# A change to a kernel

A Trainium2 kernel in Tile for eight cores. Each change is traced through the code before it is run; then its result is given, and at the end why.

## The inputs

From the reference program:

~~~python
D_MODEL = 1024
BATCH = 1
SEQ = 512
DEPTH = 1
CHUNK = 64
GMLP_BLOCK = 128
GMLP_GROUPS = 8
GMLP_WIDTH = D_MODEL
GMLP_GROUP_WIDTH = GMLP_WIDTH // GMLP_GROUPS
HEAD_DIM = 64
N_HEADS = D_MODEL // HEAD_DIM
N_KV_HEADS = 4
WINDOW = 128
WINDOW_CHUNKS = WINDOW // CHUNK
ATTN_WIDTH = N_HEADS * HEAD_DIM
KV_WIDTH = N_KV_HEADS * HEAD_DIM
IN_SPLITS = (GMLP_WIDTH, GMLP_WIDTH, ATTN_WIDTH, KV_WIDTH, KV_WIDTH, D_MODEL, D_MODEL)
IN_WIDTH = sum(IN_SPLITS)
N_GROUPS = 4
EXPERTS_PER_GROUP = 8
N_EXPERTS = N_GROUPS * EXPERTS_PER_GROUP
TOP_K = 2
D_EXPERT = D_MODEL // 2
EPS = 1e-6
NEG_INF = -1e30
kernel_name = "hybrid_gmlp_swa_hmoe_block"
_drawn_inputs = setup_float32
def setup_float32(seed: int = 0) -> dict:
    key = jax.random.key(0)
    ks = jax.random.split(key, 24)
    f32 = jnp.float32
    L = DEPTH
    def nrm(k, shape, scale):
        return jax.random.normal(k, shape, f32) * scale
    return {
        "x": nrm(ks[0], (BATCH, SEQ, D_MODEL), 1.0),
        "norm_mix_g": 1.0 + nrm(ks[1], (L, D_MODEL), 0.02),
        "w_in": nrm(ks[2], (L, D_MODEL, IN_WIDTH), D_MODEL ** -0.5),
        "gate_bias": nrm(ks[3], (L, 2 * D_MODEL), 0.1),
        "gmlp_ln_g": 1.0 + nrm(ks[4], (L, GMLP_WIDTH), 0.02),
        "gmlp_ln_b": nrm(ks[5], (L, GMLP_WIDTH), 0.02),
        "gmlp_w_s": nrm(ks[6], (L, GMLP_GROUPS, GMLP_BLOCK, GMLP_BLOCK), 0.5 * GMLP_BLOCK ** -0.5),
        "gmlp_b_s": 1.0 + nrm(ks[7], (L, GMLP_GROUPS, GMLP_BLOCK), 0.1),
        "attn_sinks": nrm(ks[8], (L, N_HEADS), 0.5),
        "w_branch_a": nrm(ks[9], (L, GMLP_WIDTH, D_MODEL), GMLP_WIDTH ** -0.5),
        "w_branch_b": nrm(ks[10], (L, ATTN_WIDTH, D_MODEL), ATTN_WIDTH ** -0.5),
        "w_out": nrm(ks[11], (L, D_MODEL, D_MODEL), D_MODEL ** -0.5),
        "norm_ffn_g": 1.0 + nrm(ks[12], (L, D_MODEL), 0.02),
        "w_router_group": nrm(ks[13], (L, D_MODEL, N_GROUPS), D_MODEL ** -0.5),
        "b_router_group": nrm(ks[14], (L, N_GROUPS), 0.01),
        "w_router_expert": nrm(ks[15], (L, D_MODEL, N_EXPERTS), D_MODEL ** -0.5),
        "b_router_expert": nrm(ks[16], (L, N_EXPERTS), 0.01),
        "w_gate": nrm(ks[17], (L, N_EXPERTS, D_MODEL, D_EXPERT), D_MODEL ** -0.5),
        "w_up": nrm(ks[18], (L, N_EXPERTS, D_MODEL, D_EXPERT), D_MODEL ** -0.5),
        "w_down": nrm(ks[19], (L, N_EXPERTS, D_EXPERT, D_MODEL), D_EXPERT ** -0.5),
        "norm_final_g": 1.0 + nrm(ks[20], (D_MODEL,), 0.02),
    }
def setup_float32(seed=0):
    import zlib
    import numpy as np
    out = dict(_drawn_inputs(seed))
    spreads = {}
    factors = {'gmlp_ln_g': 3.913,
     'gmlp_ln_b': 4.912,
     'attn_sinks': 3.509,
     'b_router_group': 4.166,
     'b_router_expert': 3.314,
     'norm_final_g': 2.95}
    for name, (base, spread) in spreads.items():
        noise = np.random.default_rng([zlib.crc32(name.encode()), seed]).standard_normal(out[name].shape)
        drawn = base * np.exp(spread * noise) if base else spread * noise
        out[name] = __import__('jax').numpy.asarray(drawn.astype(out[name].dtype))
    for name, factor in factors.items():
        out[name] = (out[name] * factor).astype(out[name].dtype)
    return out
def setup_inputs():
    return {k: jnp.asarray(v).astype(jnp.bfloat16) for k, v in setup_float32(0).items()}
~~~

## The kernel

This version passes the check below.

~~~python
import numpy as np
import ml_dtypes
from concourse import mybir
import concourse.bass as bass
BF = mybir.dt.bfloat16
F32 = mybir.dt.float32
ACT = mybir.ActivationFunctionType
OP = mybir.AluOpType
AX = mybir.AxisListType
EPS = 1e-6
NEG = -1e30
CAP = 64
def input_shard_spec():
    E = ("core_a", "core_b", "hbm")
    C = ("core_a", "core_b")
    return {
        "gmlp_ln_g": (None, C),
        "gmlp_ln_b": (None, C),
        "gmlp_w_s": (None, C, None, None),
        "gmlp_b_s": (None, C, None),
        "attn_sinks": (None, C),
        "w_branch_a": (None, None, C),
        "w_branch_b": (None, None, C),
        "w_gate": (None, E, None, None),
        "w_up": (None, E, None, None),
        "w_down": (None, E, None, None),
    }
def _const_bf():
    p = np.arange(128)
    ident = np.eye(128)
    ltri = ((p[:, None] % 64) < (p[None, :] % 64)) * 1.0
    comb = ((p[:, None] % 64) == (p[None, :] % 64)) * 1.0
    ones = np.ones((128, 128))
    iota = np.broadcast_to(np.arange(1, CAP + 1), (128, CAP))
    return np.concatenate([ident, ltri, comb, ones, iota], 1).astype(ml_dtypes.bfloat16)
def _dist():
    i = np.arange(128)[:, None]
    j = np.arange(192)[None, :]
    dist = np.abs(i + 64 - j).astype(np.float32)
    valid = np.where(i < 64, j < 128, j >= 64)
    d = np.where(valid, dist, 1e32)
    def perm(t, h):
        return np.concatenate([t[:, 64:], t[:, :64]][::1 - 2 * h], 1)
    return np.stack([perm(d, h) for h in range(2)], 1).astype(ml_dtypes.bfloat16)
def _first():
    return np.stack([np.full((1, 64), NEG), np.zeros((1, 64))]).astype(ml_dtypes.bfloat16)
def _slopes():
    return -np.power(2.0, -8.0 * (np.arange(16) + 1) / 16).astype(np.float32).reshape(4, 4)
WINDOWS = {"start": 2, "a": 2, "b": 3, "m": 4, "c": 99}
def kernel(tc, ins, outs):
    nc = tc.nc
    G = [list(range(8))]
    cbf_d = nc.inline_tensor(_const_bf(), name="const_bf")
    dist_d = nc.inline_tensor(_dist(), name="dist_tab")
    first_d = nc.inline_tensor(_first(), name="first_tab")
    slope_d = nc.inline_tensor(_slopes(), name="slope_tab")
    V, S, P, T = nc.vector, nc.scalar, nc.gpsimd, nc.tensor
    dma = nc.sync.dma_start
    pid = nc.sync.partition_id()
    bit = nc.sync.snap(pid % 2)
    cg = nc.sync.snap(pid // 2)
    w_in = ins["w_in"]
    DEP = mybir.DependencyInfo(mybir.DependencyClass.Sync, mybir.DependencyReason.DATA)
    ORD = mybir.DependencyInfo(mybir.DependencyClass.NoSync, mybir.DependencyReason.DATA)
    with tc.sbuf_pool(name="sb", bufs=1) as sb, tc.psum_pool(name="ps", bufs=8) as psp:
        def tl(name, shape, dt=BF, tag=None, bufs=None):
            kw = {}
            if tag:
                kw["tag"] = tag
            if bufs:
                kw["bufs"] = bufs
            return sb.tile(shape, dt, name=name, **kw)
        def bank(name, shape=(128, 512), dt=F32):
            return psp.tile(list(shape), dt, name=name, tag="bank")
        with tc.high_priority():
            pidv = nc.vector.partition_id()
            bitv = nc.vector.snap(pidv % 2)
            offv = [nc.vector.snap((1 - bitv) * 128), nc.vector.snap(bitv * 256)]
            pidt = nc.tensor.partition_id()
            offt = [nc.tensor.snap((1 - pidt % 2) * 128), nc.tensor.snap((pidt % 2) * 256)]
        st_all = tl("st_all", [128, 8, 12], F32)
        a_all = tl("a_all", [128, 8, 256])
        b_all = tl("b_all", [128, 8, 256])
        m_all = tl("m_all", [128, 8, 64])
        hn_all = tl("hn_all", [128, 8, 512])
        c_all = tl("c_all", [128, 8, 4], F32)
        y_all = [a_all, b_all]
        ho = hn_all[:].rearrange("p (j r) (u f) -> p j r u f", j=2, u=2)
        o_all = [ho[:, j].rearrange("p r u f -> p (r u) f") for j in range(2)]
        shared = dict(st=st_all, a=a_all, b=b_all, m=m_all, hn=hn_all, c=c_all,
                      y0=y_all[0], y1=y_all[1], o0=o_all[0], o1=o_all[1])
        bufs = [st_all, a_all, b_all, m_all, hn_all, c_all]
        wz = tl("wz", [128, 512])
        V.memset(wz[:], 0.0)
        wj = tl("wj", [128, 8], F32)
        warm = bank("warm")
        wd = tl("wd", [128, 2])
        for i in range(2):
            V.tensor_copy(wd[:, i:i + 1], wz[:, bass.ds(offv[i], 1)])
            T.matmul(warm[:, 0:128], wz[:, 0:128], wz[:, bass.ds(offt[i], 128)], start=True, stop=True)
        V.tensor_copy(wd[:, 0:1], wz[:, bass.ds(bitv, 1)])
        def warm_pe(n):
            for _ in range(n):
                T.matmul(warm[:], wz[:, 0:128], wz[:], start=True, stop=True)
        x_sb = tl("x_sb", [128, 3, 1024], tag="t8a")
        xw = ins["x"][0]
        adma = nc.scalar.dma_start
        cbf = tl("cbf", [128, 512 + CAP])
        dd = tl("dd", [128, 2, 192])
        sm = tl("sm", [8, 128])
        sm2 = tl("sm2", [8, 128])
        adma(out=cbf[:], in_=cbf_d[:, :])
        adma(out=dd[:], in_=dist_d[:, :, :])
        adma(out=sm[:], in_=ins["norm_mix_g"][0].rearrange("(k p) -> k p", p=128))
        S.activation(wj[:], wz[:, 0:8], ACT.Gelu)
        for b in range(2):
            dma(out=x_sb[:, 1 + b, :], in_=xw[bass.ds(bit * 256 + b * 128, 128), :])
        ident = cbf[:, 0:128]
        ltri = cbf[:, 128:256]
        comb = cbf[:, 256:384]
        ones = cbf[:, 384:512]
        iota = cbf[:, 512:512 + CAP]
        def wcols(t, off, n):
            return dma(out=t, in_=w_in[0, :, bass.ds(off, n)].rearrange("(k p) n -> p k n", p=128))
        wv = tl("wv", [128, 8, 320], tag="t5")
        wqu = tl("wqu", [128, 2, 8, 256], tag="t8d")
        wq, wu = wqu[:, 0], wqu[:, 1]
        wk = tl("wk", [128, 8, 128])
        wgg = tl("wgg", [128, 2, 8, 256], tag="t8e")
        wcols(wv[:, :, 0:256], cg * 256 + 1024, 256)
        dma(out=x_sb[:, 0, :], in_=xw[bass.ds((2 - bit) * 128, 128), :])
        wcols(wk[:, :, 0:64], cg * 64 + 3072, 64)
        wcols(wq, cg * 256 + 2048, 256)
        wcols(wu, cg * 256, 256)
        fm = tl("fm", [1, 64])
        dma(out=fm[:], in_=first_d[bass.ds(bit, 1)].rearrange("o p j -> (o p) j"))
        sk = tl("sk", [128, 4])
        dma(out=sk[:], in_=ins["attn_sinks"][0].partition_broadcast(128))
        nsl = tl("nsl", [128, 4], F32)
        dma(out=nsl[:], in_=slope_d[bass.ds(cg, 1)].rearrange("o h -> (o h)").partition_broadcast(128))
        wcols(wv[:, :, 256:320], cg * 64 + 3328, 64)
        ws = tl("ws", [128, 2, 128])
        dma(out=ws[:], in_=ins["gmlp_w_s"][0].rearrange("g i j -> i g j"))
        bs = tl("bs", [128, 2, 128])
        dma(out=bs[:], in_=ins["gmlp_b_s"][0].partition_broadcast(128))
        gbv = ins["gate_bias"][0].rearrange("(r p) -> r p", p=128)
        dma(out=sm2[0:2, :], in_=gbv[bass.ds(cg * 2, 2), :])
        dma(out=sm2[2:4, :], in_=gbv[bass.ds(cg * 2 + 8, 2), :])
        dma(out=sm2[4:6, :], in_=ins["gmlp_ln_g"][0].rearrange("(r p) -> r p", p=128))
        dma(out=sm2[6:8, :], in_=ins["gmlp_ln_b"][0].rearrange("(r p) -> r p", p=128))
        wcols(wgg[:, 0], cg * 256 + 3584, 256)
        wcols(wgg[:, 1], cg * 256 + 4608, 256)
        wa = tl("wa", [128, 8, 256])
        wb = tl("wb", [128, 8, 256])
        dma(out=wa[:], in_=ins["w_branch_a"][0].rearrange("(k p) n -> p k n", p=128))
        lastw = dma(out=wb[:], in_=ins["w_branch_b"][0].rearrange("(k p) n -> p k n", p=128))
        wo = tl("wo", [128, 8, 1024], tag="t16")
        wor = ins["w_out"][0].rearrange("(k p) n -> p k n", p=128)
        pieces = [(wo[:, 2 * i:2 * i + 2, :], wor[:, 2 * i:2 * i + 2, :]) for i in range(4)]
        wge, wue = [], []
        for e in range(4):
            for nm, lst in (("w_gate", wge), ("w_up", wue)):
                t = tl(f"{nm}{e}", [128, 8, 512])
                src = ins[nm][0, e].rearrange("(k p) n -> p k n", p=128)
                pieces += [(t[:, 4 * i:4 * i + 4, :], src[:, 4 * i:4 * i + 4, :]) for i in range(2)]
                lst.append(t)
        state = {"next": 0, "last": lastw}
        def release(point, after=None):
            n = WINDOWS[point]
            for i in range(n):
                if state["next"] >= len(pieces):
                    return
                dst, src = pieces[state["next"]]
                state["next"] += 1
                d = dma(out=dst, in_=src)
                tc.add_manual_dep(d.ins, state["last"].ins.name, ORD, reason="weights in order")
                if i == 0 and after is not None:
                    tc.add_manual_dep(d.ins, after.ins.name, DEP, reason="keep the queues free for an exchange")
                state["last"] = d
        release("start")
        xo = tl("xo", [128, 512])
        gf = tl("gf", [128, 512])
        gl = tl("gl", [128, 512])
        def half(t, hf):
            return t.rearrange("(j u f) -> u j f", j=2, u=2)[hf]
        for hf in range(2):
            hp_ = slice(hf * 64, hf * 64 + 64)
            for j in range(2):
                c0 = j * 512 + hf * 256
                dma(out=xo[hp_, j * 256:j * 256 + 256], in_=xw.rearrange("(p r) d -> r p d", r=8)[bass.ds(pid, 1), :, c0:c0 + 256].rearrange("o p d -> (o p) d"))
            dma(out=gf[hp_, :].rearrange("p (j f) -> p j f", j=2), in_=half(ins["norm_ffn_g"][0], hf).partition_broadcast(64))
            dma(out=gl[hp_, :].rearrange("p (j f) -> p j f", j=2), in_=half(ins["norm_final_g"], hf).partition_broadcast(64))
        wr = tl("wr", [128, 2, 4, 36])
        wrg = tl("wrg", [128, 2, 16])
        wre = tl("wre", [128, 2, 128])
        for a in range(2):
            for t, nm in ((wrg, "w_router_group"), (wre, "w_router_expert")):
                dma(out=t[a * 64:a * 64 + 64], in_=ins[nm][0, a * 512:a * 512 + 512].rearrange("(h p j) n -> p h (j n)", h=2, j=4))
        P.tensor_copy(wr[:, :, :, 0:4], wrg[:].rearrange("p h (j n) -> p h j n", j=4))
        P.tensor_copy(wr[:, :, :, 4:36], wre[:].rearrange("p h (j n) -> p h j n", j=4))
        br = tl("br", [128, 36])
        dma(out=br[:, 0:4], in_=ins["b_router_group"][0].partition_broadcast(128))
        dma(out=br[:, 4:36], in_=ins["b_router_expert"][0].partition_broadcast(128))
        def add_down():
            wd01 = tl("wd01", [128, 2, 4, 1024], tag="t16")
            wd2 = tl("wd2", [128, 4, 1024], tag="t8a")
            wd3 = tl("wd3", [128, 4, 1024], tag="t8e")
            wde = [wd01[:, 0], wd01[:, 1], wd2[:], wd3[:]]
            for j in range(2):
                for e in (2, 3, 0, 1):
                    src = ins["w_down"][0, e].rearrange("(k p) n -> p k n", p=128)
                    pieces.append((wde[e][:, :, j * 512:j * 512 + 512], src[:, :, j * 512:j * 512 + 512]))
            return wde
        nh = tl("nh", [128, 4], F32)
        P.memset(nh[:], -0.5)
        def rsqrt(out, in_, scale, n=1):
            t = tl(out.name + "_t", [128, n], F32)
            V.tensor_scalar(t[:], in_, scale, EPS, OP.mult, OP.add)
            P.tensor_tensor(out[:], t[:], nh[:, 0:n], OP.pow)
        ms = tc.manual_schedule(engines={mybir.EngineType.PE, mybir.EngineType.Activation, mybir.EngineType.DVE, mybir.EngineType.Pool})
        with ms, tc.collective(replica_groups=G, shared_outs=[t[:] for t in bufs], sems=len(shared)) as cc:
            sems = dict(zip(shared, cc.sems))
            def bcast(key, src, **kw):
                inc = cc.remote_dma_broadcast_einops(shared[key][:], src, remote_sem=sems[key], **kw)
                cc.wait_inc(sems[key], inc, acquire=[shared[key][:]])
                return cc.last_trigger
            A2A = dict(rearrange="R p S f -> S p R f")
            AG = dict(repeat="R p f -> S p R f")
            smt_ps = bank("smt_ps", [128, 8], BF)
            T.transpose(smt_ps[:], sm[:], ident[0:8, 0:8])
            gmix = tl("gmix", [128, 8], F32)
            V.tensor_copy(gmix[:], smt_ps[:])
            combf = tl("combf", [128, 128], F32)
            P.tensor_copy(combf[:], comb)
            ss = tl("ss", [128, 3], F32)
            rx = [tl(f"rx{b}", [128, 1], F32) for b in range(3)]
            drh = tl("drh", [128, 3, 128])
            drl = tl("drl", [128, 3, 128])
            xT = tl("xT", [128, 8, 384])
            def warm_on(t, n):
                f = t[:]
                while len(f.shape) > 2:
                    f = f.rearrange("p a b -> p (a b)") if len(f.shape) == 3 else f.rearrange("p a b c -> p (a b c)")
                for _ in range(n):
                    T.matmul(warm[:], wz[:, 0:128], f, start=True, stop=True)
            def transpose_in(b):
                sq = tl(f"sq{b}", [128, 1024], tag="sq", bufs=1)
                S.activation(sq[:], x_sb[:, b, :], ACT.Square, accum_out=ss[:, b:b + 1])
                tp = bank(f"xt_ps{b}", [128, 8, 128], BF)
                for k in range(8):
                    T.transpose(tp[:, k, :], x_sb[:, b, k * 128:(k + 1) * 128], ident)
                return tp
            def transpose_out(b, tp):
                V.tensor_tensor(xT[:, :, b * 128:(b + 1) * 128], tp[:],
                                gmix[:].unsqueeze(2).to_broadcast([128, 8, 128]), OP.mult)
            def diag_r(b):
                V.tensor_scalar(drh[:, b, :], ident, rx[b][:], None, OP.mult)
                V.scalar_tensor_tensor(drl[:, b, :], ident, rx[b][:], drh[:, b, :], OP.mult, OP.subtract)
            warm_pe(4)
            tps = [transpose_in(b) for b in (1, 2)]
            transpose_out(1, tps[0])
            rsqrt(rx[1], ss[:, 1:2], 1.0 / 1024)
            transpose_out(2, tps[1])
            rsqrt(rx[2], ss[:, 2:3], 1.0 / 1024)
            v_sb = tl("v_sb", [128, 2, 256])
            va_sb = tl("va_sb", [128, 3, 64])
            st = tl("st", [128, 12], F32)
            vps = []
            for b in range(2):
                vp = bank(f"v_ps{b}", [128, 256])
                vps.append(vp)
                for k in range(8):
                    T.matmul(vp[:], xT[:, k, (b + 1) * 128:(b + 2) * 128], wv[:, k, 0:256], start=(k == 0), stop=(k == 7))
            tp0 = transpose_in(0)
            for b in range(2):
                S.activation(v_sb[:, b, :], vps[b][:], ACT.Gelu, scale=rx[b + 1][:])
            V.tensor_copy(wk[:, :, 64:128], wk[:, :, 0:64])
            diag_r(1)
            rsqrt(rx[0], ss[:, 0:1], 1.0 / 1024)
            diag_r(2)
            for b in range(2):
                V.bn_stats(st[:, b * 6:b * 6 + 6], v_sb[:, b, :])
            bcast("st", st[:], **AG)
            transpose_out(0, tp0)
            diag_r(0)
            def proj(w, name, rhs):
                pp = bank(name, [128, 2, 256])
                for c in range(2):
                    for k in range(8):
                        T.matmul(pp[:, c, :], w[:, k, c * 128:(c + 1) * 128], rhs(k), start=(k == 0), stop=(k == 7))
                return pp
            kT = tl("kT", [128, 320])
            qT = tl("qT", [128, 2, 256])
            uT = tl("uT", [128, 2, 256])
            qp = proj(wq, "q_ps", lambda k: xT[:, k, 128:384])
            rb_ps = bank("rb_ps", [128, 384])
            T.matmul(rb_ps[:], ones, drh[:].rearrange("p b t -> p (b t)"), start=True, stop=False)
            T.matmul(rb_ps[:], ones, drl[:].rearrange("p b t -> p (b t)"), start=False, stop=True)
            rB = tl("rB", [128, 384], F32)
            S.copy(rB[:], rb_ps[:])
            rB2 = rB[:, 128:384].unsqueeze(1).to_broadcast([128, 2, 256])
            nsink = tl("nsink", [128, 8], F32)
            V.tensor_scalar(nsink[:].rearrange("p (h b) -> p h b", h=4), sk[:].unsqueeze(2).to_broadcast([128, 4, 2]), -1.0, None, OP.mult)
            tbb = tl("tbb", [128, 2, 4, 192], tag="t6")
            tbh, tbl = tbb[:, 0], tbb[:, 1]
            for n in range(2):
                V.tensor_scalar(tbh[:, n], dd[:, n % 2], nsl[:, n:n + 1], None, OP.mult)
                V.scalar_tensor_tensor(tbl[:, n], dd[:, n % 2], nsl[:, n:n + 1], tbh[:, n], OP.mult, OP.subtract)
            for n in range(2, 4):
                tf = tl(f"tf{n}", [128, 192], F32, tag="tf", bufs=1)
                P.tensor_scalar(tf[:], dd[:, n % 2], nsl[:, n:n + 1], None, OP.mult)
                P.tensor_copy(tbh[:, n], tf[:])
                P.tensor_tensor(tbl[:, n], tf[:], tbh[:, n], OP.subtract)
            kp = bank("k_ps", [128, 320])
            for k in range(8):
                T.matmul(kp[:], wk[:, k, :], xT[:, k, 64:384], start=(k == 0), stop=(k == 7))
            vap = bank("va_ps", [128, 3, 64])
            for b in range(3):
                for k in range(8):
                    T.matmul(vap[:, b, :], xT[:, k, b * 128:(b + 1) * 128], wv[:, k, 256:320], start=(k == 0), stop=(k == 7))
            smt2_ps = bank("smt2_ps", [128, 8], BF)
            T.transpose(smt2_ps[:], sm2[:], ident[0:8, 0:8])
            wsT_ps = bank("wsT_ps", [128, 2, 128], BF)
            for g in range(2):
                T.transpose(wsT_ps[:, g, :], ws[:, g, :], ident)
            up = proj(wu, "u_ps", lambda k: xT[:, k, 128:384])
            V.scalar_tensor_tensor(qT[:], qp[:], 0.125, rB2, OP.mult, OP.mult)
            V.tensor_tensor(kT[:], kp[:], rB[:, 64:384], OP.mult)
            for b in range(3):
                V.tensor_scalar(va_sb[:, b, :], vap[:, b, :], rx[b][:], None, OP.mult)
            smt = tl("smt", [128, 8], F32)
            V.tensor_copy(smt[:], smt2_ps[:])
            gbh = tl("gbh", [128, 4], F32)
            V.tensor_scalar(gbh[:], smt[:, 0:4], 0.5, None, OP.mult)
            wsT = tl("wsT", [128, 2, 128])
            V.tensor_copy(wsT[:], wsT_ps[:])
            V.memset(wsT[64:128, :, 0:64], 0.0)
            va2_ps = bank("va2_ps", [64, 2, 64])
            T.matmul(va2_ps[:], ident[64:128, 64:128], va_sb[64:128, 0:2, :], start=True, stop=True)
            va2 = tl("va2", [64, 2, 64])
            rs_ps = bank("rs_ps", [128, 2, 128])
            T.matmul(rs_ps[:], ones, wsT[:], start=True, stop=True)
            stx = tl("stx", [128, 4, 12], F32)
            V.tensor_copy(stx[:], st_all[:].rearrange("p (c s) f -> p s c f", s=2)[:, bass.ds(bitv, 1)].rearrange("p o c f -> p (o c) f"))
            mv = tl("mv", [128, 2, 2], F32)
            for b in range(2):
                V.bn_aggr(mv[:, b, :], stx[:, :, b * 6:b * 6 + 6])
            rv = tl("rv", [128, 2], F32)
            rsqrt(rv, mv[:, :, 1], 1.0, 2)
            uf = tl("uf", [128, 2, 256], F32, tag="t2", bufs=2)
            V.tensor_tensor(uf[:], up[:], rB2, OP.mult)
            S.activation(uT[:], uf[:], ACT.Gelu)
            vn = tl("vn", [128, 2, 256])
            for b in range(2):
                V.tensor_scalar(vn[:, b, :], v_sb[:, b, :], mv[:, b, 0:1], rv[:, b:b + 1], OP.subtract, OP.mult)
            V.tensor_copy(va2[:], va2_ps[:])
            ebias = tl("ebias", [128, 2, 128], F32)
            for g in range(2):
                V.scalar_tensor_tensor(ebias[:, g, :], rs_ps[:, g, :], smt[:, 6 + g:7 + g], bs[:, g, :], OP.mult, OP.add)
            sp = [[None, None], [None, None]]
            pr = tl("pr", [128, 2, 2, 384])
            mx = tl("mx", [128, 8], F32)
            nmx = tl("nmx", [128, 8], F32)
            es = tl("es", [128, 8], F32)
            den = tl("den", [128, 8], F32)
            rden = tl("rden", [128, 8], F32)
            def scores(c):
                for h in range(2):
                    s_ = bank(f"s_ps{c}{h}", [128, 2, 192])
                    sp[c][h] = s_
                    for t in (tbh, tbl):
                        T.matmul(s_[:], ident, t[:, 2 * c + h].unsqueeze(1).to_broadcast([128, 2, 192]), start=(t is tbh), stop=False)
                    f0 = 128 if h == 0 else 0
                    T.matmul(s_[:, 0, f0:f0 + 64], ones[0:1, :], fm[:], start=False, stop=False)
                for b in range(2):
                    for part in range(2):
                        for h in range(2):
                            hs = slice(h * 64, h * 64 + 64)
                            m0, p0 = (0, 128) if h == 0 else (64, 0)
                            q_ = qT[hs, c, b * 128:(b + 1) * 128]
                            if part == 0:
                                T.matmul(sp[c][h][:, b, m0:m0 + 128], q_, kT[hs, b * 128 + 64:b * 128 + 192], start=False, stop=False)
                            else:
                                T.matmul(sp[c][h][:, b, p0:p0 + 64], q_, kT[hs, b * 128:b * 128 + 64], start=False, stop=(b == 1))
            def row_max(c):
                for h in range(2):
                    n = c * 4 + h * 2
                    V.tensor_reduce(mx[:, n:n + 2], sp[c][h][:], AX.X, OP.max)
                    V.scalar_tensor_tensor(nmx[:, n:n + 2], mx[:, n:n + 2], -1.0, nsink[:, n:n + 2], OP.mult, OP.min)
                V.tensor_tensor(es[:, c * 4:c * 4 + 4], nmx[:, c * 4:c * 4 + 4], nsink[:, c * 4:c * 4 + 4], OP.subtract)
            def exps(c):
                n = c * 4
                for h in range(2):
                    for b in range(2):
                        i = n + h * 2 + b
                        S.activation(pr[:, c, b, h * 192:h * 192 + 192], sp[c][h][:, b, :], ACT.Exp,
                                     bias=nmx[:, i:i + 1], accum_out=den[:, i:i + 1])
                S.activation(es[:, n:n + 4], es[:, n:n + 4], ACT.Exp)
            def normalize(c):
                n = c * 4
                V.tensor_tensor(den[:, n:n + 4], den[:, n:n + 4], es[:, n:n + 4], OP.add)
                V.reciprocal(rden[:, n:n + 4], den[:, n:n + 4])
                for b in range(2):
                    for h in range(2):
                        i = n + h * 2 + b
                        pv = pr[:, c, b, h * 192:h * 192 + 192]
                        V.tensor_scalar(pv, pv, rden[:, i:i + 1], None, OP.mult)
            att = [bank("att_ps0", [128, 256]), None]
            pts = {}
            def values_t(c):
                for b in range(2):
                    ptp = bank(f"pt_ps{c}{b}", [128, 3, 128], BF)
                    for i in range(3):
                        T.transpose(ptp[:, i, :], pr[:, c, b, i * 128:(i + 1) * 128], ident)
                    pt = tl(f"pt{c}{b}", [128, 3, 128], tag="pt", bufs=4)
                    (V.tensor_copy if b == 0 else S.copy)(pt[:], ptp[:])
                    pts[c, b] = pt
            def values(c):
                for b in range(2):
                    for h in range(2):
                        o = att[c][h * 64:h * 64 + 64, b * 128:(b + 1) * 128]
                        T.matmul(o, va_sb[:, b + 1, :], pts[c, b][:, 2 * h, :], start=True, stop=False)
                        lp_ = va2[:, b, :] if h == 0 else va_sb[64:128, b, :]
                        T.matmul(o, lp_, pts[c, b][h * 64:h * 64 + 64, 1, :], start=False, stop=True)
            scores(0)
            sv = bank("sv_ps", [128, 2, 2, 128])
            for b in range(2):
                for g in range(2):
                    T.matmul(sv[:, g, b, :], vn[:, b, g * 128:(g + 1) * 128], wsT[:, g, :], start=True, stop=True)
            scores(1)
            row_max(0)
            exps(0)
            svs = tl("svs", [128, 2, 2, 128], F32, tag="t2", bufs=2)
            a_src = tl("a_src", [128, 4, 2, 2, 128], tag="t5")
            for g in range(2):
                V.scalar_tensor_tensor(svs[:, g], sv[:, g], smt[:, 4 + g:5 + g],
                                       ebias[:, g, :].unsqueeze(1).to_broadcast([128, 2, 128]), OP.mult, OP.add)
            row_max(1)
            exps(1)
            normalize(0)
            tg = [tl(f"tg{i}", [128, 2, 256], F32) for i in range(2)]
            gps = [None, None]
            def gate(i, c):
                if c == 0:
                    gps[i] = bank(f"g_ps{i}", [128, 2, 256])
                for b in range(2):
                    for k in range(8):
                        T.matmul(gps[i][:, c, b * 128:(b + 1) * 128], wgg[:, i, k, c * 128:(c + 1) * 128],
                                 xT[:, k, bass.ds(offt[b], 128)], start=(k == 0), stop=(k == 7))
            def gate_act(i):
                V.tensor_tensor(tg[i][:], gps[i][:], rBG[:].rearrange("p b t -> p (b t)").unsqueeze(1).to_broadcast([128, 2, 256]), OP.mult)
                for c in range(2):
                    S.activation(tg[i][:, c], tg[i][:, c], ACT.Tanh, bias=gbh[:, 2 * i + c:2 * i + c + 1], scale=0.5)
            rBG = tl("rBG", [128, 2, 128], F32)
            gate(0, 0)
            gate(0, 1)
            values_t(0)
            V.tensor_tensor(a_src[:, 0].rearrange("p b g t -> p g b t"), svs[:],
                            uT[:].rearrange("p g (b t) -> p g b t", b=2), OP.mult)
            fa = a_src[:].rearrange("p q s c t -> p q (s c t)")
            V.tensor_copy(fa[:, 1:3], fa[:, 0:1].to_broadcast([128, 2, 512]))
            si = V.tensor_copy(fa[:, 3], fa[:, 0])
            def flat(src):
                return src[:].rearrange("p q s c t -> p (q s) (c t)")
            bcast("a", flat(a_src), **A2A)
            release("a", after=si)
            gate(1, 0)
            values(0)
            normalize(1)
            att_src = tl("att_src", [128, 4, 2, 2, 128], tag="t8a")
            def att_out(c):
                ap = att[c][:].rearrange("p (b t) -> p b t", b=2)
                V.tensor_copy(att_src[:, 0, :, c], ap)
                S.copy(att_src[:, 1, :, c], ap)
                si = V.tensor_copy(att_src[:, 2, :, c], att_src[:, 0, :, c])
                S.copy(att_src[:, 3, :, c], att_src[:, 1, :, c])
                return si
            values_t(1)
            att_out(0)
            att[1] = bank("att_ps1", [128, 256])
            gate(1, 1)
            values(1)
            si = att_out(1)
            bcast("b", flat(att_src), **A2A)
            release("b", after=si)
            for i in range(2):
                V.tensor_copy(rBG[:, i, :], rB[:, bass.ds(offv[i], 128)])
            gate_act(0)
            gate_act(1)
            yab = [[bank(f"y{n}_ps{c}", [128, 256]) for c in range(2)] for n in "ab"]
            m1 = tl("m1", [128, 2, 256], F32, tag="t2", bufs=2)
            m2 = tl("m2", [128, 2, 256], F32, tag="t2", bufs=2)
            m_src = tl("m_src", [128, 8, 4, 16])
            for i, (w, al, mm) in enumerate(((wa, a_all, m1), (wb, b_all, m2))):
                alv = al[:].rearrange("p (q s) (c t) -> p q c s t", s=2, c=2)
                for c in range(2):
                    yy = yab[i][c]
                    for k in range(8):
                        T.matmul(yy[:], w[:, k, c * 128:(c + 1) * 128], alv[:, k // 2, k % 2], start=(k == 0), stop=(k == 7))
                    if i == 1 and c == 1:
                        warm_pe(4)
                    V.scalar_tensor_tensor(mm[:, c], tg[i][:, c], 1.0, yy[:], OP.add, OP.mult)
                    if i == 1:
                        mi = V.tensor_tensor(m_src[:, :, 2 * c:2 * c + 2].rearrange("p s b i -> p b i s"),
                                             m1[:, c].rearrange("p (b i s) -> p b i s", b=2, s=8),
                                             m2[:, c].rearrange("p (b i s) -> p b i s", b=2, s=8), OP.add)
            bcast("m", m_src[:].rearrange("p s b i -> p s (b i)"), **A2A)
            warm_on(m_src, 4)
            mal = tl("mal", [128, 4, 4, 2, 16])
            mav = m_all[:].rearrange("p (c s) (b i) -> p c s b i", s=2, b=4)
            V.tensor_copy(mal[:, :, :, 0, :], mav[:, :, 0])
            release("m", after=mi)
            S.copy(mal[:, :, :, 1, :], mav[:, :, 1])
            malf = mal[:].rearrange("p g (c b) s i -> p (g c) (b s i)", c=2)
            h = tl("h", [128, 512], F32)
            hg = tl("hg", [128, 512])
            nf_s = tl("nf_s", [128, 2], F32)
            nf_ps = bank("nf_ps", [128, 1])
            for j in range(2):
                js = slice(j * 256, j * 256 + 256)
                hp = bank(f"h_ps{j}", [128, 256])
                for k in range(8):
                    for hf in range(2):
                        c0 = j * 512 + hf * 256
                        T.matmul(hp[hf * 64:hf * 64 + 64, :], malf[:, k, :], wo[:, k, c0:c0 + 256], start=(k == 0), stop=(k == 7))
                V.scalar_tensor_tensor(h[:, js], hp[:], 0.5, xo[:, js], OP.mult, OP.add)
                sqj = tl(f"nf_sq{j}", [128, 256], tag="sq", bufs=1)
                S.activation(sqj[:], h[:, js], ACT.Square, accum_out=nf_s[:, j:j + 1])
                V.tensor_tensor(hg[:, js], h[:, js], gf[:, js], OP.mult)
            for j in range(2):
                T.matmul(nf_ps[:], combf[:], nf_s[:, j:j + 1], start=(j == 0), stop=(j == 1))
            rh = tl("rh", [128, 1], F32)
            rsqrt(rh, nf_ps[:], 1.0 / 1024)
            hnT_ps = bank("hnT_ps", [128, 4, 128], BF)
            for j in range(4):
                T.transpose(hnT_ps[:, j, :], hg[:].rearrange("q (p j) -> q j p", j=4)[:, j, :], ident)
            hnT = tl("hnT", [128, 4, 128])
            V.tensor_copy(hnT[:], hnT_ps[:])
            hn = tl("hn", [128, 512])
            V.scalar_tensor_tensor(hn[:], h[:], rh[:], gf[:], OP.mult, OP.mult)
            bcast("hn", hn[:], **AG)
            lp = bank("l_ps", [128, 36])
            for d in range(2):
                for k in range(8):
                    hf, j = divmod(k, 4)
                    T.matmul(lp[d * 64:d * 64 + 64, :], hnT[:, j, hf * 64:hf * 64 + 64], wr[:, hf, j, :], start=(k == 0), stop=(k == 7))
            warm_on(hn, 7)
            lg = tl("lg", [128, 36], F32)
            V.scalar_tensor_tensor(lg[:], lp[:], rh[:], br[:], OP.mult, OP.add)
            ngm = tl("ngm", [128, 1], F32)
            V.tensor_reduce(ngm[:], lg[:, 0:4], AX.X, OP.max, negate=True)
            ge = tl("ge", [128, 4], F32)
            gs = tl("gs", [128, 1], F32)
            S.activation(ge[:], lg[:, 0:4], ACT.Exp, bias=ngm[:], accum_out=gs[:])
            goff = tl("goff", [128, 4], F32)
            V.tensor_scalar(goff[:], lg[:, 0:4], ngm[:], 0.0, OP.add, OP.is_lt)
            el = tl("el", [128, 4, 8], F32)
            V.scalar_tensor_tensor(el[:], goff[:].unsqueeze(2).to_broadcast([128, 4, 8]), NEG,
                                   lg[:, 4:36].rearrange("p (g e) -> p g e", g=4), OP.mult, OP.add)
            elf = el[:].rearrange("p g e -> p (g e)")
            t8 = tl("t8", [128, 8], F32)
            V.max(t8[:], elf)
            nv1 = tl("nv1", [128, 1], F32)
            V.tensor_scalar(nv1[:], t8[:, 0:1], -1.0, None, OP.mult)
            ee = tl("ee", [128, 32], F32)
            S.activation(ee[:], elf, ACT.Exp, bias=nv1[:])
            se = tl("se", [128, 32], F32)
            ed = tl("ed", [128, 1], F32)
            V.scalar_tensor_tensor(se[:], elf, t8[:, 1:2], ee[:], OP.is_ge, OP.mult, accum_out=ed[:])
            V.tensor_tensor(ed[:], ed[:], gs[:], OP.mult)
            rd = tl("rd", [128, 1], F32)
            V.reciprocal(rd[:], ed[:])
            cw = tl("cw", [128, 32], F32)
            ci = V.tensor_scalar(cw[:], se[:], rd[:], None, OP.mult)
            bcast("c", cw[:], rearrange="R p (S e) -> S p R e")
            cb = tl("cb", [128, 8, 4])
            V.tensor_copy(cb[:], c_all[:])
            mk = tl("mk", [128, 8, 4])
            V.tensor_scalar(mk[:], c_all[:], 0.0, None, OP.is_gt)
            wde = add_down()
            release("c", after=ci)
            pos = bank("pos_ps", [128, 8, 4])
            T.matmul(pos[:].rearrange("p r e -> p (r e)"), ltri[0:64, :], mk[0:64].rearrange("p r e -> p (r e)"), start=True, stop=False)
            for r in range(7):
                T.matmul(pos[:, r + 1:, :], ones[0:64, :], mk[0:64, r:r + 1, :].to_broadcast([64, 7 - r, 4]), start=False, stop=(r == 6))
            psel = tl("psel", [128, 8, 4])
            V.scalar_tensor_tensor(psel[:], pos[:], 1.0, mk[:], OP.add, OP.mult)
            moe = tl("moe", [128, 2, 2048], tag="t8d")
            oh = moe[:, 0].rearrange("p (r e s) -> p r e s", r=8, e=4)
            ohf = moe[:, 0].rearrange("p (r q) -> p r q", r=8)
            for r in range(8):
                V.tensor_tensor(oh[:, r], psel[:, r].unsqueeze(2).to_broadcast([128, 4, CAP]),
                                                       iota.unsqueeze(1).to_broadcast([128, 4, CAP]), OP.is_equal)
            xe = tl("xe", [128, 8, 256], tag="t6")
            xp = [[bank(f"xe_ps{j2}{hf}", [128, 2, 256]) for hf in range(2)] for j2 in range(2)]
            for r in range(8):
                for j in range(4):
                    for hf in range(2):
                        hs = slice(hf * 64, hf * 64 + 64)
                        T.matmul(xp[j // 2][hf][:, j % 2, :], hn_all[hs, r, j * 128:(j + 1) * 128], ohf[hs, r, :], start=(r == 0 and j % 2 == 0), stop=(r == 7 and j % 2 == 1))
            for j2 in range(2):
                V.tensor_copy(xe[:, 4 * j2:4 * j2 + 2, :], xp[j2][0][:])
                S.copy(xe[:, 4 * j2 + 2:4 * j2 + 4, :], xp[j2][1][:])
            ohT = tl("ohT", [128, 2, 8, 64])
            for g in range(2):
                op_ = bank(f"ohT_ps{g}", [128, 8, 64], BF)
                for r in range(8):
                    T.transpose(op_[:, r, :], ohf[0:64, r, g * 128:(g + 1) * 128], ident[0:64, 0:64])
                V.tensor_copy(ohT[:, g], op_[:])
            sw_ps = bank("sw_ps", [128, 2, 4])
            for g in range(2):
                for r in range(8):
                    T.matmul(sw_ps[:, g, :], ohf[0:64, r, g * 128:(g + 1) * 128], cb[0:64, r, :], start=(r == 0), stop=(r == 7))
            sw = tl("sw", [128, 2], F32)
            for g in range(2):
                for q in range(2):
                    V.tensor_copy(sw[q * 64:q * 64 + 64, g:g + 1], sw_ps[q * 64:q * 64 + 64, g, 2 * g + q:2 * g + q + 1])
            hT = []
            for e in range(4):
                gu = bank(f"gu_ps{e}", [128, 2, 4, CAP])
                for i, w in enumerate((wge[e], wue[e])):
                    for n in range(4):
                        for k in range(8):
                            T.matmul(gu[:, i, n, :], w[:, k, n * 128:(n + 1) * 128], xe[:, k, e * CAP:(e + 1) * CAP], start=(k == 0), stop=(k == 7))
                sg = tl(f"sg{e}", [128, 4, CAP], F32, tag="sg", bufs=2)
                S.activation(sg[:], gu[:, 0], ACT.Silu)
                t = tl(f"hT{e}", [128, 4, CAP])
                V.tensor_tensor(t[:], sg[:], gu[:, 1], OP.mult)
                hT.append(t)
            ye = moe[:, 1].rearrange("p (j g f) -> p j g f", j=2, g=2)
            ysb = tl("ysb", [128, 2, 8, 256], tag="t8b")
            fp = bank("f_ps", [128, 2, 256])
            h2 = tl("h2", [128, 2, 256], F32, tag="t2", bufs=2)
            for j in range(2):
                for g in (1, 0):
                    yp = bank(f"ye_ps{j}{g}", [128, 2, 256])
                    for hf in range(2):
                        for n in range(4):
                            for q in range(2):
                                e = 2 * g + q
                                c0 = j * 512 + hf * 256
                                lastye = T.matmul(yp[q * 64:q * 64 + 64, hf, :], hT[e][:, n, :], wde[e][:, n, c0:c0 + 256], start=(n == 0), stop=(n == 3))
                    V.tensor_scalar(ye[:, j, g, 0:256], yp[:, 0, :], sw[:, g:g + 1], None, OP.mult)
                    S.activation(ye[:, j, g, 256:512], yp[:, 1, :], ACT.Copy, scale=sw[:, g:g + 1])
                for rp in range(4):
                    yp = bank(f"y_ps{j}{rp}", [128, 2, 256])
                    for ri in range(2):
                        for g in (1, 0):
                            for hf in range(2):
                                ym = T.matmul(yp[hf * 64:hf * 64 + 64, ri, :], ohT[:, g, rp * 2 + ri, :], ye[:, j, g, hf * 256:hf * 256 + 256], start=(g == 1), stop=(g == 0))
                                tc.add_manual_dep(ym.ins, lastye.ins.name, ORD, reason="down projections first")
                    if rp % 2:
                        S.copy(ysb[:, j, 2 * rp:2 * rp + 2, :], yp[:])
                    else:
                        V.tensor_copy(ysb[:, j, 2 * rp:2 * rp + 2, :], yp[:])
                bcast(f"y{j}", ysb[:, j], **A2A)
            hv = h[:].rearrange("p (j f) -> p j f", j=2)
            nl_s = tl("nl_s", [128, 2], F32)
            nl_ps = bank("nl_ps", [128, 1])
            hg2 = tl("hg2", [128, 2, 256], F32, tag="t2", bufs=2)
            for j in range(2):
                for r in range(8):
                    T.matmul(fp[:, j, :], ident, y_all[j][:, r, :], start=(r == 0), stop=(r == 7))
                V.tensor_tensor(h2[:, j, :], fp[:, j, :], hv[:, j, :], OP.add)
                sqj = tl(f"nl_sq{j}", [128, 256], tag="sq", bufs=1)
                S.activation(sqj[:], h2[:, j, :], ACT.Square, accum_out=nl_s[:, j:j + 1])
                T.matmul(nl_ps[:], combf[:], nl_s[:, j:j + 1], start=(j == 0), stop=(j == 1))
                V.tensor_tensor(hg2[:, j, :], h2[:, j, :], gl[:, j * 256:(j + 1) * 256], OP.mult)
            rl = tl("rl", [128, 1], F32)
            rsqrt(rl, nl_ps[:], 1.0 / 1024)
            outv = outs[0][0].rearrange("(p r) f -> p r f", r=8)
            for j in range(2):
                on = tl(f"on{j}", [128, 256])
                V.tensor_scalar(on[:], hg2[:, j, :], rl[:], None, OP.mult)
                bcast(f"o{j}", on[:], **AG)
                for hf in range(2):
                    c0 = j * 512 + hf * 256
                    dma(out=outv[:, :, c0:c0 + 256], in_=o_all[j][hf * 64:hf * 64 + 64])
~~~

## The check

Each version is built for the chip and then run in the instruction-level simulator with its race detector on. The run must end, and the outputs must be finite and agree with the reference within bounds. A version can fail by a data race, a semaphore race, a deadlock, NaN or inf, wrong values, a read of memory that it has not written, or a refusal by the build. The simulator fills memory that was never written with NaN and refuses most reads of bytes that still belong to an earlier tile. Tile gives a tile its slot at its first write; tiles of one tag take their slots in the order in which the code first writes them, while other ready work may be reordered; a deadlock over slots is found when the kernel is built.

## Change 1, to the kernel above

~~~diff
--- before.py
+++ after.py
@@ -46,13 +46,14 @@
     return np.stack([np.full((1, 64), NEG), np.zeros((1, 64))]).astype(ml_dtypes.bfloat16)
 def _slopes():
     return -np.power(2.0, -8.0 * (np.arange(16) + 1) / 16).astype(np.float32).reshape(4, 4)
-WINDOWS = {"start": 2, "a": 2, "b": 3, "m": 4, "c": 99}
+WINDOWS = {"start": 4, "a": 1, "b": 3, "m": 4, "c": 99}
 def kernel(tc, ins, outs):
     nc = tc.nc
     G = [list(range(8))]
     cbf_d = nc.inline_tensor(_const_bf(), name="const_bf")
     dist_d = nc.inline_tensor(_dist(), name="dist_tab")
     first_d = nc.inline_tensor(_first(), name="first_tab")
+    hsel_d = nc.inline_tensor(np.kron(np.eye(2), np.ones((1, 64))).astype(ml_dtypes.bfloat16), name="half_sel")
     slope_d = nc.inline_tensor(_slopes(), name="slope_tab")
     V, S, P, T = nc.vector, nc.scalar, nc.gpsimd, nc.tensor
     dma = nc.sync.dma_start
@@ -181,23 +182,22 @@
         xo = tl("xo", [128, 512])
         gf = tl("gf", [128, 512])
         gl = tl("gl", [128, 512])
-        def half(t, hf):
-            return t.rearrange("(j u f) -> u j f", j=2, u=2)[hf]
         for hf in range(2):
             hp_ = slice(hf * 64, hf * 64 + 64)
             for j in range(2):
                 c0 = j * 512 + hf * 256
                 dma(out=xo[hp_, j * 256:j * 256 + 256], in_=xw.rearrange("(p r) d -> r p d", r=8)[bass.ds(pid, 1), :, c0:c0 + 256].rearrange("o p d -> (o p) d"))
-            dma(out=gf[hp_, :].rearrange("p (j f) -> p j f", j=2), in_=half(ins["norm_ffn_g"][0], hf).partition_broadcast(64))
-            dma(out=gl[hp_, :].rearrange("p (j f) -> p j f", j=2), in_=half(ins["norm_final_g"], hf).partition_broadcast(64))
+        gr = tl("gr", [2, 2, 512], tag="sq", bufs=1)
+        dma(out=gr[:, 0, :].rearrange("u (j f) -> u j f", j=2), in_=ins["norm_ffn_g"][0].rearrange("(j u f) -> u j f", j=2, u=2))
+        dma(out=gr[:, 1, :].rearrange("u (j f) -> u j f", j=2), in_=ins["norm_final_g"].rearrange("(j u f) -> u j f", j=2, u=2))
+        hsel = tl("hsel", [2, 128])
+        dma(out=hsel[:], in_=hsel_d[:, :])
         wr = tl("wr", [128, 2, 4, 36])
         wrg = tl("wrg", [128, 2, 16])
         wre = tl("wre", [128, 2, 128])
         for a in range(2):
             for t, nm in ((wrg, "w_router_group"), (wre, "w_router_expert")):
                 dma(out=t[a * 64:a * 64 + 64], in_=ins[nm][0, a * 512:a * 512 + 512].rearrange("(h p j) n -> p h (j n)", h=2, j=4))
-        P.tensor_copy(wr[:, :, :, 0:4], wrg[:].rearrange("p h (j n) -> p h j n", j=4))
-        P.tensor_copy(wr[:, :, :, 4:36], wre[:].rearrange("p h (j n) -> p h j n", j=4))
         br = tl("br", [128, 36])
         dma(out=br[:, 0:4], in_=ins["b_router_group"][0].partition_broadcast(128))
         dma(out=br[:, 4:36], in_=ins["b_router_expert"][0].partition_broadcast(128))
@@ -483,10 +483,16 @@
             si = att_out(1)
             bcast("b", flat(att_src), **A2A)
             release("b", after=si)
+            P.tensor_copy(wr[:, :, :, 0:4], wrg[:].rearrange("p h (j n) -> p h j n", j=4))
+            P.tensor_copy(wr[:, :, :, 4:36], wre[:].rearrange("p h (j n) -> p h j n", j=4))
             for i in range(2):
                 V.tensor_copy(rBG[:, i, :], rB[:, bass.ds(offv[i], 128)])
             gate_act(0)
             gate_act(1)
+            for i, t in enumerate((gf, gl)):
+                gb_ps = bank(f"gb_ps{i}")
+                T.matmul(gb_ps[:], hsel[:], gr[:, i, :], start=True, stop=True)
+                S.copy(t[:], gb_ps[:])
             yab = [[bank(f"y{n}_ps{c}", [128, 256]) for c in range(2)] for n in "ab"]
             m1 = tl("m1", [128, 2, 256], F32, tag="t2", bufs=2)
             m2 = tl("m2", [128, 2, 256], F32, tag="t2", bufs=2)
@@ -544,7 +550,7 @@
                 for k in range(8):
                     hf, j = divmod(k, 4)
                     T.matmul(lp[d * 64:d * 64 + 64, :], hnT[:, j, hf * 64:hf * 64 + 64], wr[:, hf, j, :], start=(k == 0), stop=(k == 7))
-            warm_on(hn, 7)
+            warm_on(hn, 14)
             lg = tl("lg", [128, 36], F32)
             V.scalar_tensor_tensor(lg[:], lp[:], rh[:], br[:], OP.mult, OP.add)
             ngm = tl("ngm", [128, 1], F32)
@@ -639,20 +645,18 @@
                             for q in range(2):
                                 e = 2 * g + q
                                 c0 = j * 512 + hf * 256
-                                lastye = T.matmul(yp[q * 64:q * 64 + 64, hf, :], hT[e][:, n, :], wde[e][:, n, c0:c0 + 256], start=(n == 0), stop=(n == 3))
+                                T.matmul(yp[q * 64:q * 64 + 64, hf, :], hT[e][:, n, :], wde[e][:, n, c0:c0 + 256], start=(n == 0), stop=(n == 3))
                     V.tensor_scalar(ye[:, j, g, 0:256], yp[:, 0, :], sw[:, g:g + 1], None, OP.mult)
                     S.activation(ye[:, j, g, 256:512], yp[:, 1, :], ACT.Copy, scale=sw[:, g:g + 1])
-                for rp in range(4):
-                    yp = bank(f"y_ps{j}{rp}", [128, 2, 256])
-                    for ri in range(2):
-                        for g in (1, 0):
+                yps = [bank(f"y_ps{j}{rp}", [128, 2, 256]) for rp in range(4)]
+                for g in (1, 0):
+                    for rp in range(4):
+                        for ri in range(2):
                             for hf in range(2):
-                                ym = T.matmul(yp[hf * 64:hf * 64 + 64, ri, :], ohT[:, g, rp * 2 + ri, :], ye[:, j, g, hf * 256:hf * 256 + 256], start=(g == 1), stop=(g == 0))
-                                tc.add_manual_dep(ym.ins, lastye.ins.name, ORD, reason="down projections first")
-                    if rp % 2:
-                        S.copy(ysb[:, j, 2 * rp:2 * rp + 2, :], yp[:])
-                    else:
-                        V.tensor_copy(ysb[:, j, 2 * rp:2 * rp + 2, :], yp[:])
+                                T.matmul(yps[rp][hf * 64:hf * 64 + 64, ri, :], ohT[:, g, rp * 2 + ri, :], ye[:, j, g, hf * 256:hf * 256 + 256],
+                                         start=(g == 1 and ri == 0), stop=(g == 0 and ri == 1))
+                        if g == 0:
+                            (S.copy if rp % 2 else V.tensor_copy)(ysb[:, j, 2 * rp:2 * rp + 2, :], yps[rp][:])
                 bcast(f"y{j}", ysb[:, j], **A2A)
             hv = h[:].rearrange("p (j f) -> p j f", j=2)
             nl_s = tl("nl_s", [128, 2], F32)
@@ -671,7 +675,10 @@
             outv = outs[0][0].rearrange("(p r) f -> p r f", r=8)
             for j in range(2):
                 on = tl(f"on{j}", [128, 256])
-                V.tensor_scalar(on[:], hg2[:, j, :], rl[:], None, OP.mult)
+                if j == 0:
+                    V.tensor_scalar(on[:], hg2[:, j, :], rl[:], None, OP.mult)
+                else:
+                    S.activation(on[:], hg2[:, j, :], ACT.Copy, scale=rl[:])
                 bcast(f"o{j}", on[:], **AG)
                 for hf in range(2):
                     c0 = j * 512 + hf * 256
~~~

### Trace

1. The diff, in order.
   - `WINDOWS`: "start" 2→4, "a" 2→1. This touches weight DMA issue on the sync queue.
   - New inline DRAM tensor `hsel_d`, [2,128] bf16.
   - `gf` and `gl` lose their broadcast DMAs. New `gr` [2,2,512] bf16, `tag="sq", bufs=1`, is filled by two DMAs. New `hsel` [2,128] is filled by one DMA.
   - The two `P.tensor_copy` into `wr` move from the preamble to after exchange "b".
   - After `gate_act(1)`: two matmuls `hsel` × `gr` into banks `gb_ps0/1`, with `S.copy` into `gf` and `gl`.
   - `warm_on(hn, 7)` becomes 14.
   - The `y_ps` loop is reordered: four banks held at once, new start/stop flags, and the manual deps on `lastye` removed.
   - `on1` is made by ScalarE instead of VectorE.

2. `WINDOWS`. The first four entries of `pieces` are `wo` (four two-k slices), then 16 halves of `w_gate`/`w_up`, 20 in all.
   - Start issues 4, so all of `wo`. Then "a" issues 1 (first half of `w_gate0`), "b" 3 and "m" 4, which makes 12.
   - At "c", `add_down()` appends 8 more, and 99 covers the remaining 16. Every piece is still issued, and `wo` is issued before its reads in `hp`.
   - `release("a")` with n=1 still runs `i == 0`, so the DEP edge exists. This closes.

3. `hsel_d`. `np.kron(np.eye(2), np.ones((1, 64)))` is [2,128]: row 0 is one on columns 0–63, row 1 on 64–127. `T.matmul(gb_ps[:], hsel[:], gr[:, i, :], ...)` contracts over 2 partitions into [128,512] fp32, one 2 KiB bank.
   - Partitions 0–63 receive row u=0 and 64–127 row u=1. `"(j u f) -> u j f"` gives u as the half, with j,f on the free axis, which matches the old `half`.
   - Each sum is one value times 1 plus a value times 0, so bf16 is recovered exactly. Values and shapes hold.

4. The slot of `gr`. Does tag "sq" hold other tiles? Yes.
   - `sq = tl(f"sq{b}", [128, 1024], tag="sq", bufs=1)` in `transpose_in`, called with b = 1, 2, then 0.
   - `nf_sq0/1` and `nl_sq0/1`, later.
   - All name `bufs=1`, and `gr` does too, so there is exactly one slot.

5. Order of first writes on tag "sq".
   - Before the change: sq1, sq2, sq0, nf_sq0, nf_sq1, nl_sq0, nl_sq1. Each is written by one `S.activation` and never read, so it frees at once.
   - After the change: `gr` is first written by `dma(out=gr[:, 0, :]...)`, which the code places in the preamble, ahead of `with ms, tc.collective(...)`. So `gr` takes the slot first, then sq1.
   - The slot frees for sq1 only after the last accessor of `gr`. Its accessors are two DMAs and two matmuls, and the last is the `i = 1` matmul into `gb_ps1`, printed after `gate_act(1)`.

6. Can that matmul run before sq1 is written? The manual schedule names PE, Activation, DVE and Pool, so those queues follow the printed order.
   - On PE, the `gb_ps` matmuls come after `transpose_in`, the `v_ps` matmuls, `proj(wq…)`, the `rb_ps` matmuls, `scores`, `values` and `gate`.
   - `S.activation(sq[:], x_sb[:, 1, :], ACT.Square, accum_out=ss[:, 1:2])` waits for the slot. It also produces `ss[:, 1:2]`.
   - `rsqrt(rx[1], ss[:, 1:2], ...)` needs that sum, and `diag_r(1)` needs `rx[1]` to write `drh[:, 1]`.
   - `T.matmul(rb_ps[:], ones, drh[:]...)` needs `drh`. It stands on PE before the `gb_ps` matmul.

7. The cycle therefore reads: sq1's activation waits for the release of `gr`; the release waits for the `gb_ps1` matmul; that matmul stands on PE behind `rb_ps`; `rb_ps` waits for `drh`; `drh` waits for `rx[1]`; `rx[1]` waits for `ss[:, 1:2]`; and that is written by sq1's activation.
   - Could reordering escape it? Even without PE's fixed order, ACT's own order puts the sq1 Square before `S.copy(t[:], gb_ps[:])`. That alone would not block the matmul.
   - PE's order does block it, and the `rb_ps` matmuls feeding `scores` are real dependents of sq1. Nothing printed lets the `gb_ps` matmuls move ahead of `rb_ps`.

8. `wr` copies moved. Writers are the Pool copies, and the first reader is the `lp` matmul much later. `wrg` and `wre` have their own tags, so holding them longer costs no slot. This closes.

9. `y_ps` flags. `start=(g == 1 and ri == 0)` is per `hf`. The output is partitions 0–63 or 64–127, two distinct quadrant pairs.
   - The PSUM page of the Trainium skill says that `first_mm` clears bits over the whole bank on the quadrants written.
   - For rp=0, g=1: ri=0 clears and overwrites columns 0–255; ri=1 finds clear bits and overwrites 256–511. In g=0 both add. For rp=3 it is the same on its own bank, and evacuation follows at g=0. Sums are right.
   - Banks: four `yps` and two `ye_ps` fit in eight, and the freed ones are evacuated by S and V in order.

10. Removing `ORD` on `lastye` drops ordering only; reads of `ye` remain tracked data dependencies. `warm_on(hn, 14)` writes only `warm`, with start on every matmul. `on1` through `ACT.Copy` with `scale=rl[:]` is the form already used for `ye`, SBUF to SBUF with a [128,1] scale, legal for ScalarE.

11. Weighing. Values, flags, shapes and engines of the new pieces all hold. The one fault is certain on every schedule: `gr` occupies the only "sq" slot until a PE instruction that itself depends on sq1. A cycle over slots is found when the kernel is built. The forecast is a deadlock there, before any simulation.

Verdict before the run: it deadlocks (chance of passing: 3 in 100).

### Result

The version deadlocked.

~~~text
concourse.bass_interp.DeadlockException: Deadlock detected!
Tile sq1_222 (needed by I-223, InstActivation from kernel.py::248) is waiting for a slot of tag 'sq' of pool 'sb' (bufs=1); all of that tag's slots are held by gr_183.
If the tiles on a line above must be live at the same time, raise bufs= for their tag or give some of them another tag.
Core 0, ins I-234, InstActivation from kernel.py::248 deadlocked waiting for instruction I-223, InstActivation from kernel.py::248 to start in instruction I-234
Core 0, ins I-246, InstTensorScalarPtr from kernel.py::218 deadlocked waiting for instruction I-223, InstActivation from kernel.py::248 to complete in instruction I-246
Core 0, ins I-247, InstTensorTensor from kernel.py::219 deadlocked waiting for instruction I-246, InstTensorScalarPtr from kernel.py::218 to complete in instruction I-247
Core 0, ins I-248, InstTensorTensor from kernel.py::254 deadlocked waiting for instruction I-246, InstTensorScalarPtr from kernel.py::218 to start in instruction I-248
Core 0, ins I-250, InstTensorScalarPtr from kernel.py::218 deadlocked waiting for instruction I-234, InstActivation from kernel.py::248 to complete in instruction I-250
Core 0, ins I-250, InstTensorScalarPtr from kernel.py::218 deadlocked waiting for instruction I-248, InstTensorTensor from kernel.py::254 to start in instruction I-250
Core 0, ins I-251, InstTensorTensor from kernel.py::219 deadlocked waiting for instruction I-250, InstTensorScalarPtr from kernel.py::218 to complete in instruction I-251
Core 0, ins I-251, InstTensorTensor from kernel.py::219 deadlocked waiting for instruction I-247, InstTensorTensor from kernel.py::219 to start in instruction I-251
Core 0, ins I-265, InstMatmult from kernel.py::273 deadlocked waiting for instruction I-248, InstTensorTensor from kernel.py::254 to complete in instruction I-265
Core 0, ins I-266, InstMatmult from kernel.py
~~~

## Trying a fix

Steps 5 to 7 found this fault. The message's holder gr_183 is the tile `gr`, and sq1_222, needed by I-223 at line 248, is the first Square. A repair must place the first write of `gr` behind that of `sq0`, ahead of `nf_sq0`.

~~~diff
--- before.py
+++ after.py
@@ -188,7 +188,4 @@
                 c0 = j * 512 + hf * 256
                 dma(out=xo[hp_, j * 256:j * 256 + 256], in_=xw.rearrange("(p r) d -> r p d", r=8)[bass.ds(pid, 1), :, c0:c0 + 256].rearrange("o p d -> (o p) d"))
-        gr = tl("gr", [2, 2, 512], tag="sq", bufs=1)
-        dma(out=gr[:, 0, :].rearrange("u (j f) -> u j f", j=2), in_=ins["norm_ffn_g"][0].rearrange("(j u f) -> u j f", j=2, u=2))
-        dma(out=gr[:, 1, :].rearrange("u (j f) -> u j f", j=2), in_=ins["norm_final_g"].rearrange("(j u f) -> u j f", j=2, u=2))
         hsel = tl("hsel", [2, 128])
         dma(out=hsel[:], in_=hsel_d[:, :])
@@ -273,4 +270,7 @@
                     T.matmul(vp[:], xT[:, k, (b + 1) * 128:(b + 2) * 128], wv[:, k, 0:256], start=(k == 0), stop=(k == 7))
             tp0 = transpose_in(0)
+            gr = tl("gr", [2, 2, 512], tag="sq", bufs=1)
+            dma(out=gr[:, 0, :].rearrange("u (j f) -> u j f", j=2), in_=ins["norm_ffn_g"][0].rearrange("(j u f) -> u j f", j=2, u=2))
+            dma(out=gr[:, 1, :].rearrange("u (j f) -> u j f", j=2), in_=ins["norm_final_g"].rearrange("(j u f) -> u j f", j=2, u=2))
             for b in range(2):
                 S.activation(v_sb[:, b, :], vps[b][:], ACT.Gelu, scale=rx[b + 1][:])
~~~

The slot passes from sq1, sq2 and sq0 to `gr`, then to nf_sq0. For the slot the `gr` DMAs wait only for sq0's Square, and the `gb_ps` matmuls stand on PE before the `h_ps` matmuls that nf_sq0 needs, so no cycle remains. The tag stays at 2048 bytes, where a tag of its own would add that much to a nearly full SBUF. The remaining risk is a second fault in the untested rest of the change, such as the four `yps` banks. Chance of passing: 87 in 100.

The patched version passed the check.

The run confirms that the patched version is built and passes; it was not run on a chip. The patch cures the fault, and every part of the change stays. It gives up the early start of the `gr` DMAs, which now wait for sq0's Square, and nf_sq0's Square now waits for the `gb_ps` matmuls. The place that the try says a repair "must" give `gr` is needed only while `gr` stays under tag "sq" with `bufs=1` and the `gb_ps` matmuls stay where they are printed: another tag whose slot is free over that span could also hold it, if SBUF has the room.

## Why change 1 failed

The deciding rule is Tile's: a slot is taken at the tile's first write, in code order within a tag, and held until the tile's accessors are done. In the passing kernel every "sq" tile is written by one Square and never read, so the slot waited only for that Square, which stands on ACT ahead of the next one, and never for a later PE instruction.

On a chip. The build stops while the instructions are being ordered, so no program exists and nothing reaches a chip.

The trace in hindsight. The forecast was right, by the right cause. Steps 5 to 7 decided it and hold. The message confirms the holder and the waiter, and it shows the wait reaching `rsqrt` through I-246 and I-247, and PE through I-248 and the matmul I-265. As printed, cut off at I-266, it names no `gb_ps` matmul, so that closing link rests on the code.

Step 2's "99 covers the remaining 16" holds: of 20 pieces 12 are issued, 8 remain, and the 8 that `add_down()` appends make 16.

Step 10's "SBUF to SBUF" fits `on1` but not `ye`, whose source `yp` is in PSUM; nothing turns on it. What steps 9 and 10 closed is in the patched version too, which passes the simulator.

To carry over. When a tile is put under an existing tag with `bufs=1`, find its first write and its accessors, and check whether any accessor waits, through data or through its place on a manually ordered engine, for work that needs the tag's next tile.
